# A change to a kernel

A Trainium2 kernel in Tile for eight cores. Each change is traced through the code before it is run; then its result is given, and at the end why.

## The inputs

From the reference program:

~~~python
D_MODEL = 2048
BATCH = 1
SEQ = 512
DEPTH = 1
P_DIM = 256
CHUNK = 64
MIX_WIDTH = D_MODEL
MLSTM_WIDTH = MIX_WIDTH // 2
MLSTM_HEADS = 8
MLSTM_HEAD_DIM = MLSTM_WIDTH // MLSTM_HEADS
QK_CONV = 4
POOL_WIDTH = MIX_WIDTH - MLSTM_WIDTH
POOL_WINDOWS = (2, 4, 8, 16)
POOL_GROUPS = len(POOL_WINDOWS)
POOL_GROUP_WIDTH = POOL_WIDTH // POOL_GROUPS
D_FF = 4 * D_MODEL
IN_COLS = 4 * MLSTM_WIDTH + 2 * MLSTM_HEADS + POOL_WIDTH
SPLITS = [MLSTM_WIDTH, 2 * MLSTM_WIDTH, 3 * MLSTM_WIDTH, 4 * MLSTM_WIDTH,
          4 * MLSTM_WIDTH + MLSTM_HEADS, 4 * MLSTM_WIDTH + 2 * MLSTM_HEADS]
EPS = 1e-6
kernel_name = "hybrid_mlstm_pool_stream_block"
_drawn_inputs = setup_float32
def setup_float32(seed: int = 0) -> dict:
    key = jax.random.key(0)
    ks = jax.random.split(key, 24)
    H = MLSTM_HEADS
    nrm = lambda k, shape, s: jax.random.normal(k, shape, jnp.float32) * s
    gain = lambda k, shape: 1.0 + 0.05 * jax.random.normal(k, shape, jnp.float32)
    f_bias = jnp.linspace(3.0, 6.0, H, dtype=jnp.float32)
    b_gates = jnp.concatenate([
        nrm(ks[3], (DEPTH, H), 0.1),
        f_bias[None, :] + nrm(ks[4], (DEPTH, H), 0.1)], axis=-1)
    return {
        "x": nrm(ks[0], (BATCH, SEQ, D_MODEL), 1.0),
        "p": nrm(ks[1], (DEPTH, BATCH, SEQ, P_DIM), 1.0),
        "w_in": nrm(ks[2], (DEPTH, D_MODEL, IN_COLS), D_MODEL ** -0.5),
        "b_gates": b_gates,
        "w_qk_conv": nrm(ks[5], (DEPTH, QK_CONV, 2 * MLSTM_WIDTH), QK_CONV ** -0.5),
        "g_mlstm": gain(ks[6], (DEPTH, MLSTM_WIDTH)),
        "w_pool": nrm(ks[7], (DEPTH, POOL_GROUPS, POOL_GROUP_WIDTH, POOL_GROUP_WIDTH), POOL_GROUP_WIDTH ** -0.5),
        "pool_scale": gain(ks[8], (DEPTH, POOL_WIDTH)),
        "w_out": nrm(ks[9], (DEPTH, MIX_WIDTH, D_MODEL), MIX_WIDTH ** -0.5),
        "g_mix_pre": gain(ks[10], (DEPTH, D_MODEL)),
        "g_mix_post": gain(ks[11], (DEPTH, D_MODEL)),
        "w_ff1": nrm(ks[12], (DEPTH, D_MODEL, D_FF), D_MODEL ** -0.5),
        "w_ff2": nrm(ks[13], (DEPTH, D_FF, D_MODEL), D_FF ** -0.5),
        "g_ff_pre": gain(ks[14], (DEPTH, D_MODEL)),
        "g_ff_post": gain(ks[15], (DEPTH, D_MODEL)),
        "w_ple_proj": nrm(ks[16], (DEPTH, P_DIM, D_MODEL), P_DIM ** -0.5),
        "w_ple_gate": nrm(ks[17], (DEPTH, D_MODEL, D_MODEL), D_MODEL ** -0.5),
        "g_ple_gate": gain(ks[18], (DEPTH, D_MODEL)),
        "g_ple_post": gain(ks[19], (DEPTH, D_MODEL)),
    }
def setup_float32(seed=0):
    import zlib
    import numpy as np
    out = dict(_drawn_inputs(seed))
    spreads = {}
    factors = {'g_mlstm': 3.085, 'g_ple_gate': 5.804}
    for name, (base, spread) in spreads.items():
        noise = np.random.default_rng([zlib.crc32(name.encode()), seed]).standard_normal(out[name].shape)
        drawn = base * np.exp(spread * noise) if base else spread * noise
        out[name] = __import__('jax').numpy.asarray(drawn.astype(out[name].dtype))
    for name, factor in factors.items():
        out[name] = (out[name] * factor).astype(out[name].dtype)
    return out
def setup_inputs():
    return {k: jnp.asarray(v).astype(jnp.bfloat16) for k, v in setup_float32(0).items()}
~~~

## The kernel

This version passes the check below.

~~~python
import numpy as np
import ml_dtypes
import concourse.bass as bass
import concourse.tile as tile
from concourse import mybir
BF = mybir.dt.bfloat16
F32 = mybir.dt.float32
ACT = mybir.ActivationFunctionType
ALU = mybir.AluOpType
ALL8 = ("core_a", "core_b", "hbm")
EPS = 1e-6
D = 2048
GRP = [list(range(8))]
KORD = [kt for f in range(2) for kt in range(16) if (kt % 4) // 2 == f]
WINDOWS = (2, 4, 8, 16)
def input_shard_spec():
    return {
        "w_ff1": (None, None, ALL8),
        "w_ff2": (None, ALL8, None),
    }
def const_f32():
    i = np.arange(128)
    ident = np.eye(128, dtype=np.float32)
    tri = np.concatenate([(i[:, None] <= i[None, :]).astype(np.float32), np.ones((128, 128), np.float32)], 1)
    grp = ((i[:, None] % 32) == (i[None, :] % 32)).astype(np.float32) / D
    return np.concatenate([ident, tri, grp], 1)
def const_bf():
    i = np.arange(128)
    ident = np.eye(128, dtype=np.float32)
    mask = np.where(i[:, None] <= i[None, :], 0.0, -1e30).astype(np.float32)
    j = np.arange(32)
    sel = [((j[None, :] // 16 == t) & (j[None, :] % 16 == i[:, None] % 16)).astype(np.float32) for t in range(2)]
    return np.concatenate([ident, mask] + sel, 1).astype(ml_dtypes.bfloat16)
def pool_table():
    i = np.arange(128)
    tabs = []
    for c in range(8):
        w = WINDOWS[c // 2]
        d = i[None, :] - i[:, None]
        band = ((d >= 0) & (d < w)).astype(np.float64)
        eye = np.eye(128)
        first = band / np.minimum(i + 1, w)[None, :] - eye
        diag = band / w - eye
        off = ((d + 128 >= 0) & (d + 128 < w)).astype(np.float64) / w
        tabs.append(np.concatenate([first, diag, off], 1))
    return np.concatenate(tabs, 0).astype(ml_dtypes.bfloat16)
def kernel(tc, ins, outs):
    nc = tc.nc
    out = outs[0]
    pid = nc.partition_id()
    PE, V, S, G, SP = nc.tensor, nc.vector, nc.scalar, nc.gpsimd, nc.sync
    cf_d = nc.inline_tensor(const_f32(), name="cf_tab")
    cb_d = nc.inline_tensor(const_bf(), name="cb_tab")
    pt_d = nc.inline_tensor(pool_table(), name="pool_tab")
    x2 = ins["x"][0]
    p2 = ins["p"][0, 0]
    w_in = ins["w_in"][0].rearrange("(kt p) c -> p kt c", p=128)
    w_out = ins["w_out"][0]
    w_ff1 = ins["w_ff1"][0].rearrange("(kt p) c -> p kt c", p=128)
    w_ff2 = ins["w_ff2"][0].rearrange("(kt p) c -> p kt c", p=128)
    w_gate = ins["w_ple_gate"][0].rearrange("(kt p) c -> p kt c", p=128)
    w_pp = ins["w_ple_proj"][0].rearrange("(kt p) c -> p kt c", p=128)
    S.preload_act_table_set("natural_log_exp_and_others")
    with (
        tc.sbuf_pool(name="fix", bufs=1) as fix,
        tc.sbuf_pool(name="reg", bufs=1) as reg,
        tc.sbuf_pool(name="wrk", bufs=2) as wrk,
        tc.sbuf_pool(name="snd", bufs=3) as sndp,
        tc.psum_pool(name="mm", bufs=4) as mmp,
        tc.psum_pool(name="tp", bufs=2) as tpp,
        tc.psum_pool(name="sm", bufs=2) as smp,
    ):
        def mm(name):
            return mmp.tile([128, 512], F32, name=name, tag="mm")
        def sm(shape, name):
            return smp.tile(shape, F32, name=name, tag="sm")
        KB = 1024
        xt = [reg.tile([128, D], BF, name=f"x{i}", offset=4 * KB * i) for i in range(4)]
        xnT = [reg.tile([128, 16, 256], BF, name=f"xnT{h}", offset=16 * KB + 8 * KB * h) for h in range(2)]
        wqk = reg.tile([128, 16, 256], BF, name="wqk", offset=32 * KB)
        wnat = reg.tile([128, 16, 400], BF, name="wnat", offset=40 * KB)
        junk = reg.tile([128, D], BF, name="junk", offset=40 * KB + 12800)
        FT0 = 40 * KB + 12800 + 4096
        wpp = reg.tile([128, 2, D], BF, name="wpp", offset=FT0)
        WO0 = FT0 + 8 * KB
        wop = reg.tile([128, 2, D], BF, name="wop", offset=WO0)
        F10 = WO0 + 8 * KB
        wf1 = reg.tile([128, 16, 1024], BF, name="wf1", offset=F10)
        cf = fix.tile([128, 512], F32, name="cf")
        cb = fix.tile([128, 320], BF, name="cb")
        rows = fix.tile([48, 128], BF, name="rows")
        rows2 = fix.tile([16, 128], BF, name="rows2")
        bg = fix.tile([128, 16], BF, name="bg")
        gml = fix.tile([128, 128], BF, name="gml")
        ptab = fix.tile([128, 3, 128], BF, name="ptab")
        wpl = fix.tile([128, 256], BF, name="wpl")
        woh = fix.tile([128, D], BF, name="woh")
        xo = [fix.tile([128, 512], BF, name=f"xo{h}") for h in range(2)]
        po = [fix.tile([32, 256], BF, name=f"po{h}") for h in range(2)]
        gbc = {g: fix.tile([128, 512], BF, name="bc_" + g) for g in ("g_mix_post", "g_ff_post", "g_ple_post")}
        V.memset(rows2[:], 0.0)
        for lt in range(4):
            SP.dma_start(out=xt[lt][:], in_=x2[128 * lt:128 * lt + 128, :])
        S.dma_start(out=cb[:], in_=cb_d[:, :])
        S.dma_start(out=rows[0:16, :], in_=ins["g_mix_pre"][0].rearrange("(r c) -> r c", c=128))
        S.dma_start(out=rows[16:32, :], in_=ins["g_ff_pre"][0].rearrange("(r c) -> r c", c=128))
        S.dma_start(out=rows[32:48, :], in_=ins["g_ple_gate"][0].rearrange("(r c) -> r c", c=128))
        G.dma_start(out=cf[:], in_=cf_d[:, :])
        for j in range(2):
            SP.dma_start(out=wqk[:, :, 128 * j:128 * j + 128], in_=w_in[:, :, bass.ds(pid * 128 + 1024 * j, 128)])
        G.dma_start(out=rows2[0:4, :], in_=ins["w_qk_conv"][0][:, bass.ds(pid * 128, 128)])
        G.dma_start(out=rows2[4:8, :], in_=ins["w_qk_conv"][0][:, bass.ds(pid * 128 + 1024, 128)])
        G.dma_start(
            out=rows2[8:10, :],
            in_=ins["pool_scale"][0].rearrange("(r c) -> r c", c=128)[bass.ds((pid // 2) * 2, 2), :],
        )
        G.dma_start(out=bg[:], in_=ins["b_gates"][0:1, :].to_broadcast([128, 16]))
        G.dma_start(out=gml[:], in_=ins["g_mlstm"][0:1, bass.ds(pid * 128, 128)].to_broadcast([128, 128]))
        G.dma_start(out=ptab[:], in_=pt_d[bass.ds(pid * 128, 128), :].rearrange("p (a b) -> p a b", a=3))
        G.dma_start(out=wpl[:], in_=ins["w_pool"][0].rearrange("g c d -> (g c) d")[bass.ds(pid * 128, 128), :])
        for h in range(2):
            for n in range(4):
                G.dma_start(out=xo[h][32 * n:32 * n + 32, :], in_=x2[bass.ds(pid * 32 + 256 * h, 32), 512 * n:512 * n + 512])
            G.dma_start(out=po[h][:], in_=p2[bass.ds(pid * 32 + 256 * h, 32), :])
        for gname in gbc:
            for n in range(4):
                G.dma_start(out=gbc[gname][32 * n:32 * n + 32, :], in_=ins[gname][0:1, 512 * n:512 * n + 512].to_broadcast([32, 512]))
        SP.dma_start(out=wnat[:, :, 0:128], in_=w_in[:, :, bass.ds(pid * 128 + 2048, 128)])
        SP.dma_start(out=wnat[:, :, 128:144], in_=w_in[:, :, 4096:4112])
        SP.dma_start(out=wnat[:, :, 144:272], in_=w_in[:, :, bass.ds(pid * 128 + 4112, 128)])
        SP.dma_start(out=wnat[:, :, 272:400], in_=w_in[:, :, bass.ds(pid * 128 + 3072, 128)])
        SP.dma_start(out=wop[:], in_=w_out[bass.ds((pid // 2) * 256 + 1024, 256), :].rearrange("(k p) c -> p k c", p=128))
        SP.dma_start(out=woh[:], in_=w_out[bass.ds(pid * 128, 128), :])
        SP.dma_start(out=wpp[:], in_=w_pp)
        for q in range(4):
            SP.dma_start(out=wf1[:, 4 * q:4 * q + 4, :], in_=w_ff1[:, 4 * q:4 * q + 4, :])
        identb, maskb = cb[:, 0:128], cb[:, 128:256]
        sel = [cb[:, 256:288], cb[:, 288:320]]
        identf, trif, grpf = cf[:, 0:128], cf[:, 128:384], cf[:, 384:512]
        onesq = fix.tile([128, 128], F32, name="onesq")
        V.memset(onesq[:], 1.0)
        epst = fix.tile([128, 1], F32, name="epst")
        V.memset(epst[:], EPS)
        gT = fix.tile([128, 48], F32, name="gT")
        gT2 = fix.tile([128, 16], F32, name="gT2")
        def cols1():
            gps = tpp.tile([128, 48], BF, name="gps", tag="tp")
            PE.transpose(gps[:], rows[:], cb[0:48, 0:48])
            V.tensor_copy(gT[:], gps[:])
        def cols2():
            gps = tpp.tile([128, 16], BF, name="gps2", tag="tp")
            PE.transpose(gps[:], rows2[:], cb[0:16, 0:16])
            V.tensor_copy(gT2[:], gps[:])
        def rsqrt_col(dst, src, scale):
            S.activation(dst, src, ACT.Ln, bias=epst[:], scale=scale)
            S.activation(dst, dst, ACT.Exp, scale=-0.5)
        xss = fix.tile([128, 4], F32, name="xss")
        xrs = fix.tile([128, 4], F32, name="xrs")
        xng = fix.tile([128, 4], F32, name="xng")
        RB = [wrk.tile([128, 256], F32, name=f"RB{h}", tag="rl") for h in range(2)]
        def x_tr(lt, b, eng):
            h, l2 = lt // 2, lt % 2
            tp = tpp.tile([128, 8, 128], BF, name="xtp", tag="tp")
            for k in range(8):
                PE.transpose(tp[:, k, :], xt[lt][:, (8 * b + k) * 128:(8 * b + k) * 128 + 128], identb)
            dst = xnT[h][:, 8 * b:8 * b + 8, l2 * 128:l2 * 128 + 128]
            if eng is V:
                V.tensor_tensor(dst, tp[:], gT[:, 8 * b:8 * b + 8].unsqueeze(2).to_broadcast([128, 8, 128]), ALU.mult)
            else:
                for k in range(8):
                    S.activation(dst[:, k, :], tp[:, k, :], ACT.Copy, scale=gT[:, 8 * b + k:8 * b + k + 1])
        def x_sq(lt):
            S.activation(junk[:], xt[lt][:], ACT.Square, accum_out=xss[:, lt:lt + 1])
        def x_rstd(h):
            c = slice(2 * h, 2 * h + 2)
            rsqrt_col(xrs[:, c], xss[:, c], 1.0 / D)
            G.tensor_scalar(xng[:, c], xrs[:, c], -1.0, None, ALU.mult)
        def x_diag(h):
            dg = wrk.tile([128, 2, 128], F32, name="dg", bufs=1)
            for l2 in range(2):
                V.tensor_scalar(dg[:, l2, :], identf, xrs[:, 2 * h + l2:2 * h + l2 + 1], None, ALU.mult)
            return dg
        def x_bcast(h, dg):
            ps = sm([128, 256], "rbp")
            PE.matmul(ps[:], lhsT=onesq[:], rhs=dg[:].rearrange("p a b -> p (a b)"), start=True, stop=True)
            S.activation(RB[h][:], ps[:], ACT.Copy)
        qkr = fix.tile([128, 2, 3 + 512], F32, name="qkr")
        V.memset(qkr[:, :, 0:3], 0.0)
        qkT = fix.tile([128, 2, 512], BF, name="qkT")
        v1 = fix.tile([128, 4, 129], BF, name="v1")
        V.memset(v1[:, :, 128:129], 1.0)
        un = fix.tile([128, 4, 128], BF, name="un")
        acol = fix.tile([128, 4], F32, name="acol")
        carry = fix.tile([1, 2], F32, name="carry")
        Wp = fix.tile([128, D], BF, name="Wp")
        r1 = [fix.tile([128, 4, 2, 512], BF, name=f"rcv{h}") for h in range(2)]
        hna = [fix.tile([128, 8, 512], BF, name=f"hna{h}") for h in range(2)]
        go = [wrk.tile([128, 2, 128], F32, name=f"go{h}", bufs=1) for h in range(2)]
        gcol = [wrk.tile([128, 2, 2], F32, name=f"gcol{h}", bufs=1) for h in range(2)]
        def qk_mm(h, j):
            qk = mm("qk")
            for kt in range(16):
                PE.matmul(qk[:, 0:256], lhsT=wqk[:, kt, 128 * j:128 * j + 128], rhs=xnT[h][:, kt, :],
                          start=(kt == 0), stop=(kt == 15))
            return qk
        def conv_a(h, j, qk):
            c0 = 256 * h
            V.tensor_tensor(qkr[:, j, 3 + c0:3 + c0 + 256], qk[:, 0:256], RB[h][:], ALU.mult)
            zs = wrk.tile([128, 2, 256], F32, name="zs", tag="zs")
            z, sg = zs[:, 0, :], zs[:, 1, :]
            w0 = 4 * j
            V.tensor_scalar(z, qkr[:, j, c0 + 3:c0 + 259], gT2[:, w0 + 3:w0 + 4], None, ALU.mult)
            for k in range(3):
                V.scalar_tensor_tensor(z, qkr[:, j, c0 + k:c0 + k + 256], gT2[:, w0 + k:w0 + k + 1], z, ALU.mult, ALU.add)
            S.activation(sg, z, ACT.Exp, scale=-1.0)
            G.tensor_scalar(sg, sg, 1e18, 1.0, ALU.min, ALU.add)
            return h, j, z, sg
        def conv_b(h, j, z, sg):
            S.activation(sg, sg, ACT.Ln)
            S.activation(sg, sg, ACT.Exp, scale=-1.0)
            G.tensor_tensor(qkT[:, j, 256 * h:256 * h + 256], z, sg, ALU.mult)
        def vg_mm(lt):
            h, l2 = lt // 2, lt % 2
            pn = mm("pn")
            for kt in range(16):
                PE.matmul(pn[:, 0:144], lhsT=xnT[h][:, kt, 128 * l2:128 * l2 + 128], rhs=wnat[:, kt, 0:144],
                          start=(kt == 0), stop=(kt == 15))
            return pn
        def gates(h, pns):
            gt = wrk.tile([128, 2, 16], F32, name="gt")
            for l2 in range(2):
                V.scalar_tensor_tensor(gt[:, l2, :], pns[l2][:, 128:144], xrs[:, 2 * h + l2:2 * h + l2 + 1], bg[:], ALU.mult, ALU.add)
            V.tensor_copy(gcol[h][:, :, 1:2], gt[:, :, bass.ds(pid + 8, 1)])
            V.tensor_copy(gcol[h][:, :, 0:1], gt[:, :, bass.ds(pid, 1)])
            ax = wrk.tile([128, 2], F32, name="ax")
            lf = wrk.tile([128, 2], F32, name="lf")
            S.activation(ax[:], gcol[h][:, :, 1], ACT.Abs)
            S.activation(ax[:], ax[:], ACT.Exp, scale=-1.0)
            S.activation(ax[:], ax[:], ACT.Ln, bias=1.0)
            for l2 in range(2):
                lt = 2 * h + l2
                S.activation(v1[:, lt, 0:128], pns[l2][:, 0:128], ACT.Copy, scale=xrs[:, lt:lt + 1])
            V.scalar_tensor_tensor(lf[:], gcol[h][:, :, 1], 0.0, ax[:], ALU.min, ALU.subtract)
            return lf
        def uo_mm(lt):
            h, l2 = lt // 2, lt % 2
            pn = mm("pn")
            for kt in range(16):
                PE.matmul(pn[:, 0:256], lhsT=xnT[h][:, kt, 128 * l2:128 * l2 + 128], rhs=wnat[:, kt, 144:400],
                          start=(kt == 0), stop=(kt == 15))
            return pn
        def uo_post(lt, pn):
            h, l2 = lt // 2, lt % 2
            V.tensor_scalar(un[:, lt, :], pn[:, 0:128], xrs[:, lt:lt + 1], None, ALU.mult)
            g = go[h][:, l2, :]
            S.activation(g, pn[:, 128:256], ACT.Exp, scale=xng[:, lt:lt + 1])
            G.tensor_scalar(g, g, 1e18, 1.0, ALU.min, ALU.add)
            S.activation(g, g, ACT.Ln)
            S.activation(g, g, ACT.Exp, scale=-1.0)
            G.tensor_tensor(g, g, gml[:], ALU.mult)
        hT = [fix.tile([128, 2, 8, 16], BF, name=f"hT{h}") for h in range(2)]
        pT = [fix.tile([128, 2, 8, 16], BF, name=f"pT{h}") for h in range(2)]
        def perm_dst(t, l2):
            return t[:, :, 4 * l2:4 * l2 + 4, :].rearrange("p t s i -> p s t i")
        Mbs, Pts, nms, expms, hhs = [None] * 2, [None] * 2, [None] * 4, [None] * 2, [None] * 4
        def gate_rows(h, lf):
            rp = sm([1, 512], "rp")
            PE.matmul(rp[:, 0:256], lhsT=lf[:, 0:1], rhs=trif[:, 0:256], start=True, stop=False)
            PE.matmul(rp[:, 128:256], lhsT=lf[:, 1:2], rhs=trif[:, 0:128], start=False, stop=True)
            for l2 in range(2):
                PE.matmul(rp[:, 256 + 128 * l2:384 + 128 * l2], lhsT=gcol[h][:, l2, 0:1], rhs=identf, start=True, stop=True)
            brow = wrk.tile([1, 256], F32, name="brow", bufs=1)
            Mrow = wrk.tile([1, 256], F32, name="Mrow", bufs=1)
            V.tensor_scalar(brow[:], rp[:, 0:256], 0.0 if h == 0 else carry[:, 0:1], None, ALU.add)
            ar = wrk.tile([1, 256], F32, name="ar", bufs=1)
            V.tensor_tensor(ar[:], rp[:, 256:512], brow[:], ALU.subtract)
            V.tensor_tensor_scan(Mrow[:], ar[:], ar[:], 0.0 if h == 0 else carry[:, 1:2], ALU.max, ALU.max)
            nM = wrk.tile([1, 256], F32, name="nM", bufs=1)
            V.tensor_scalar(nM[:], Mrow[:], -1.0, None, ALU.mult)
            bm = wrk.tile([1, 256], F32, name="bm", bufs=1)
            V.tensor_tensor(bm[:], brow[:], Mrow[:], ALU.add)
            if h == 0:
                V.tensor_copy(carry[:, 0:1], brow[:, 255:256])
                V.tensor_copy(carry[:, 1:2], Mrow[:, 255:256])
            return ar, nM, bm
        def gate_cols(h, ar, nM, bm):
            cp = sm([128, 4], "cp")
            for l2 in range(2):
                PE.matmul(cp[:, l2:l2 + 1], lhsT=ar[:, 128 * l2:128 * l2 + 128], rhs=onesq[0:1, 0:1], start=True, stop=True)
                PE.matmul(cp[:, 2 + l2:3 + l2], lhsT=bm[:, 128 * l2:128 * l2 + 128], rhs=onesq[0:1, 0:1], start=True, stop=True)
            V.tensor_copy(acol[:, 2 * h:2 * h + 2], cp[:, 0:2])
            expms[h] = wrk.tile([128, 2], F32, name="expm")
            S.activation(expms[h][:], cp[:, 2:4], ACT.Exp, scale=-1.0)
            Mb = mm("Mb")
            PE.matmul(Mb[:, 0:256], lhsT=onesq[0:1, :], rhs=nM[:], start=True, stop=True)
            PE.matmul(Mb[:, 256:512], lhsT=onesq[0:1, :], rhs=nM[:], start=True, stop=False)
            PE.matmul(Mb[:, 256:512].rearrange("p (a b) -> p a b", a=2), lhsT=identb,
                      rhs=maskb.unsqueeze(1).to_broadcast([128, 2, 128]), start=False, stop=True)
            Mbs[h] = Mb
        def scores(h):
            c0, Mb = 256 * h, Mbs[h]
            Pts[h] = []
            for jt in range(2 * h + 2):
                W = wrk.tile([128, 256], F32, name="W")
                sp = mm("sp")
                P = wrk.tile([128, 256], BF, name=f"P{jt}", bufs=1)
                lo = 0
                if jt < 2 * h:
                    S.activation(W[:], Mb[:, 0:256], ACT.Exp, bias=acol[:, jt:jt + 1])
                elif jt == 2 * h:
                    S.activation(W[:, 0:128], Mb[:, 256:384], ACT.Exp, bias=acol[:, jt:jt + 1])
                    S.activation(W[:, 128:256], Mb[:, 128:256], ACT.Exp, bias=acol[:, jt:jt + 1])
                else:
                    lo = 128
                    S.activation(W[:, 128:256], Mb[:, 384:512], ACT.Exp, bias=acol[:, jt:jt + 1])
                PE.matmul(sp[:, lo:256], lhsT=qkT[:, 1, 128 * jt:128 * jt + 128], rhs=qkT[:, 0, c0 + lo:c0 + 256], start=True, stop=True)
                V.scalar_tensor_tensor(P[:, lo:256], sp[:, lo:256], 128.0 ** -0.5, W[:, lo:256], ALU.mult, ALU.mult)
                Pts[h].append(P)
        def numer(lt):
            h, l2 = lt // 2, lt % 2
            nm = mm("nm")
            for jt in range(lt + 1):
                PE.matmul(nm[:, 0:129], lhsT=Pts[h][jt][:, 128 * l2:128 * l2 + 128], rhs=v1[:, jt, :], start=(jt == 0), stop=(jt == lt))
            dn = wrk.tile([128, 1], F32, name="dn")
            V.scalar_tensor_tensor(dn[:], nm[:, 128:129], -1.0, expms[h][:, l2:l2 + 1], ALU.mult, ALU.max)
            V.tensor_tensor(dn[:], nm[:, 128:129], dn[:], ALU.max)
            V.reciprocal(dn[:], dn[:])
            nms[lt] = nm, dn
        def numer_b(lt):
            h, l2 = lt // 2, lt % 2
            nm, dn = nms[lt]
            ss = wrk.tile([128, 1], F32, name="hss")
            jk = wrk.tile([128, 128], BF, name="jk")
            S.activation(jk[:], nm[:, 0:128], ACT.Square, scale=dn[:], accum_out=ss[:])
            rsqrt_col(ss[:], ss[:], 1.0 / 128)
            V.tensor_tensor(ss[:], ss[:], dn[:], ALU.mult)
            hh = wrk.tile([128, 128], BF, name="hh")
            V.scalar_tensor_tensor(hh[:], nm[:, 0:128], ss[:], go[h][:, l2, :], ALU.mult, ALU.mult)
            hhs[lt] = hh
        def h_tr(lt):
            h, l2 = lt // 2, lt % 2
            tp = tpp.tile([128, 128], BF, name="htp", tag="tp")
            PE.transpose(tp[:], hhs[lt][:], identb)
            V.tensor_copy(perm_dst(hT[h], l2), tp[:].rearrange("p (s t i) -> p s t i", s=4, t=2))
        def pooling(lt):
            h, l2 = lt // 2, lt % 2
            pp = mm("pp")
            PE.matmul(pp[:, 0:128], lhsT=un[:, lt, :], rhs=ptab[:, 0 if lt == 0 else 1, :], start=True, stop=(lt == 0))
            if lt > 0:
                PE.matmul(pp[:, 0:128], lhsT=un[:, lt - 1, :], rhs=ptab[:, 2, :], start=False, stop=True)
            S.activation(perm_dst(pT[h], l2), pp[:, 0:128].rearrange("p (s t i) -> p s t i", s=4, t=2), ACT.Copy)
        def make_wt():
            tp = tpp.tile([128, 2, 128], BF, name="wtp", tag="tp")
            wT = wrk.tile([128, 2, 128], BF, name="wT")
            for k in range(2):
                PE.transpose(tp[:, k, :], wpl[:, 128 * k:128 * k + 128], identb)
                S.activation(wT[:, k, :], tp[:, k, :], ACT.Copy, scale=gT2[:, 8 + k:9 + k])
            return wT
        def make_wp(wT, n):
            ps = mm("wps")
            for k in range(2):
                PE.matmul(ps[:], lhsT=wT[:, k, :], rhs=wop[:, k, 512 * n:512 * n + 512], start=(k == 0), stop=(k == 1))
            S.activation(Wp[:, 512 * n:512 * n + 512], ps[:], ACT.Copy)
        def exchange(h, produce, stream, between=None):
            between = between or {}
            with tc.collective(replica_groups=GRP, shared_outs=[r1[h][:]], sems=1, stream=stream) as cc:
                (sem,) = cc.sems
                total = 0
                for n in range(4):
                    snd = sndp.tile([128, 2, 512], BF, name="snd")
                    for t in range(2):
                        ps = mm("ps")
                        produce(n, t, ps)
                        if n == 3:
                            S.activation(snd[:, t, 0:256], ps[:, 0:256], ACT.Copy)
                            V.tensor_copy(snd[:, t, 256:512], ps[:, 256:512])
                            total += cc.remote_dma_broadcast_einops(
                                r1[h][:, n, t, :], snd[:, t, :], remote_sem=sem,
                                rearrange="R (S i) f -> S (R i) f", sizes={"i": 16})
                        elif t == 0:
                            S.activation(snd[:, t, :], ps[:], ACT.Copy)
                        else:
                            V.tensor_copy(snd[:, t, :], ps[:])
                            total += cc.remote_dma_broadcast_einops(
                                r1[h][:, n, :, :], snd[:], remote_sem=sem,
                                rearrange="R (S i) t f -> S (R i) t f", sizes={"i": 16})
                        if 2 * n + t in between:
                            between[2 * n + t]()
                cc.wait_inc(sem, total, acquire=[r1[h][:]])
        def gather(h, mine, stream):
            with tc.collective(replica_groups=GRP, shared_outs=[hna[h][:]], sems=2, stream=stream) as cc:
                incs = [cc.remote_dma_broadcast_einops(hna[h][:, :, 256 * c:256 * c + 256], mine[:, 256 * c:256 * c + 256],
                                                       remote_sem=cc.sems[c], repeat="R p f -> S p R f") for c in range(2)]
                for c in range(2):
                    cc.wait_inc(cc.sems[c], incs[c], acquire=[hna[h][:, :, 256 * c:256 * c + 256]])
        def row_ms(src):
            jk = wrk.tile([128, 512], BF, name="rj", bufs=1)
            ss = wrk.tile([128, 1], F32, name="rss")
            S.activation(jk[:], src, ACT.Square, accum_out=ss[:])
            ps = sm([128, 1], "rps")
            PE.matmul(ps[:], lhsT=grpf, rhs=ss[:], start=True, stop=True)
            return ps
        hres = [fix.tile([128, 512], BF, name=f"hres{h}") for h in range(2)]
        hbf = [fix.tile([128, 512], BF, name=f"hbf{h}") for h in range(2)]
        st = [fix.tile([128, 8], F32, name=f"st{h}") for h in range(2)]
        def post_sum(h, gpost, mid=None):
            ps = mm("sum")
            for t in range(2):
                for n in range(4):
                    PE.matmul(ps[32 * n:32 * n + 32, :], lhsT=sel[t], rhs=r1[h][:, n, t, :], start=(t == 0), stop=(t == 1),
                              tile_position=(0, 32 * n))
            if mid:
                mid()
            ms = row_ms(ps[:])
            tmp = wrk.tile([128, 512], F32, name="tmp", tag="z", bufs=1)
            V.tensor_tensor(tmp[:], ps[:], gpost[:], ALU.mult)
            return tmp, ms
        def post_res(h, tmp, ms, resid, deferred):
            c = st[h]
            if deferred:
                S.activation(c[:, 3:4], ms[:], ACT.Ln, bias=epst[:], scale=c[:, 1:2])
                S.activation(c[:, 4:5], c[:, 3:4], ACT.Exp, scale=-0.5, bias=c[:, 2:3])
            else:
                rsqrt_col(c[:, 4:5], ms[:], 1.0)
            for f in range(2):
                w = slice(256 * f, 256 * f + 256)
                V.scalar_tensor_tensor(hbf[h][:, w], tmp[:, w], c[:, 4:5], resid[:, w], ALU.mult, ALU.add)
        def post_h(h, tmp, resid):
            V.scalar_tensor_tensor(hres[h][:], tmp[:], st[h][:, 4:5], resid, ALU.mult, ALU.add)
        def ff_stat(h):
            c, ms = st[h], row_ms(hres[h][:])
            S.activation(c[:, 0:1], ms[:], ACT.Ln, bias=epst[:], scale=1.0)
            S.activation(c[:, 1:2], c[:, 0:1], ACT.Exp, scale=-2.0)
            V.tensor_scalar(c[:, 2:3], c[:, 0:1], -1.0, None, ALU.mult)
        def gate_stat(h):
            c, ms = st[h], row_ms(hres[h][:])
            rsqrt_col(c[:, 5:6], ms[:], 1.0)
            V.tensor_scalar(c[:, 6:7], c[:, 5:6], -1.0, None, ALU.mult)
        def pre_tr(h, gcol0):
            tp = tpp.tile([128, 4, 4, 32], BF, name="hntp", tag="tp")
            hn = wrk.tile([128, 4, 4, 32], BF, name="hn")
            for f in range(2):
                for kk in (2 * f, 2 * f + 1):
                    PE.transpose(tp[:, kk, :, :].rearrange("p n t -> p (n t)"), hbf[h][:, 128 * kk:128 * kk + 128], identb)
                V.tensor_tensor(hn[:, 2 * f:2 * f + 2], tp[:, 2 * f:2 * f + 2],
                                gT[:, gcol0:gcol0 + 16].rearrange("p (n k) -> p k n", n=4)[:, 2 * f:2 * f + 2, :].unsqueeze(3).to_broadcast([128, 2, 4, 32]), ALU.mult)
            return hn
        es = [fix.tile([128, 512], F32, name=f"es{h}") for h in range(2)]
        def make_e(h):
            tp = tpp.tile([128, 2, 32], BF, name="ptp", tag="tp")
            for k in range(2):
                PE.transpose(tp[:, k, :], po[h][:, 128 * k:128 * k + 128], cb[0:32, 0:32])
            pTt = wrk.tile([128, 2, 32], BF, name="pTt")
            V.tensor_copy(pTt[:], tp[:])
            ps = mm("eps")
            for k in range(2):
                for n in range(4):
                    PE.matmul(ps[32 * n:32 * n + 32, :], lhsT=pTt[:, k, :], rhs=wpp[:, k, 512 * n:512 * n + 512],
                              start=(k == 0), stop=(k == 1), tile_position=(0, 32 * n))
            V.tensor_copy(es[h][:], ps[:])
        def out_proj(h, between=None):
            def produce(n, t, ps):
                PE.matmul(ps[:], lhsT=hT[h][:, t, :, :].rearrange("p s i -> p (s i)"), rhs=woh[:, 512 * n:512 * n + 512], start=True, stop=False)
                PE.matmul(ps[:], lhsT=pT[h][:, t, :, :].rearrange("p s i -> p (s i)"), rhs=Wp[:, 512 * n:512 * n + 512], start=False, stop=True)
            exchange(h, produce, f"s{h}", between)
        ffT = [reg.tile([128, 8, 2, 8, 16], BF, name=f"ffT{h}", offset=FT0 + 4 * KB * h) for h in range(2)]
        wf2 = [reg.tile([128, D], BF, name=f"wf2_{k}", offset=4 * KB * k) for k in range(8)]
        wg = []
        for kt in range(16):
            off = 32 * KB + 4 * KB * kt if kt < 6 else WO0 + 4 * KB * (kt - 6) if kt < 8 else F10 + 4 * KB * (kt - 8)
            wg.append(reg.tile([128, D], BF, name=f"wg{kt}", offset=off))
        loads = [(wf2[k], w_ff2[:, k, :]) for k in range(8)] + [(wg[k], w_gate[:, k, :]) for k in range(16)]
        def load_next():
            dst, src = loads.pop(0)
            S.dma_start(out=dst[:], in_=src)
        def ff1(h, ht):
            hv = hna[h][:].rearrange("p R (k n t) -> p R k n t", k=4, n=4)
            ps = mm("f1")
            for kt in KORD:
                PE.matmul(ps[:, 0:256].rearrange("p (R t) -> p R t", R=8), lhsT=wf1[:, kt, 128 * ht:128 * ht + 128],
                          rhs=hv[:, :, kt % 4, kt // 4, :], start=(kt == KORD[0]), stop=(kt == KORD[-1]))
            rl = wrk.tile([128, 256], F32, name="rl")
            S.activation(rl[:], ps[:, 0:256], ACT.Relu)
            load_next()
            rv = rl[:].rearrange("p (s t i) -> p s t i", s=8, t=2)
            V.tensor_tensor(ffT[h][:, ht, :, :, :].rearrange("p t s i -> p s t i"), rv, rv, ALU.mult)
        def ff2(h, between=None):
            def produce(n, t, ps):
                for ht in range(8):
                    PE.matmul(ps[:], lhsT=ffT[h][:, ht, t, :, :].rearrange("p s i -> p (s i)"), rhs=wf2[ht][:, 512 * n:512 * n + 512],
                              start=(ht == 0), stop=(ht == 7))
            exchange(h, produce, f"s{h}", between)
        def gate_mm(hn, ps, lo, hi):
            for kt in KORD[lo:hi]:
                for n in range(4):
                    PE.matmul(ps[32 * n:32 * n + 32, :], lhsT=hn[:, kt % 4, kt // 4, :], rhs=wg[kt][:, 512 * n:512 * n + 512],
                              start=(kt == KORD[0]), stop=(kt == KORD[-1]), tile_position=(0, 32 * n))
        def finish(h, ps):
            sg = wrk.tile([128, 512], F32, name="gsg", tag="zs")
            ws = [slice(256 * f, 256 * f + 256) for f in range(2)]
            ss = wrk.tile([128, 2], F32, name="fss")
            jk = wrk.tile([128, 512], BF, name="rj", bufs=1)
            for w in ws:
                S.activation(sg[:, w], ps[:, w], ACT.Exp, scale=st[h][:, 6:7])
                V.tensor_scalar(sg[:, w], sg[:, w], 1e18, 1.0, ALU.min, ALU.add)
            for w in ws:
                S.activation(sg[:, w], sg[:, w], ACT.Ln)
            for w in ws:
                S.activation(sg[:, w], sg[:, w], ACT.Exp, scale=-1.0)
                V.tensor_tensor(sg[:, w], sg[:, w], es[h][:, w], ALU.mult)
            for f, w in enumerate(ws):
                S.activation(jk[:, w], sg[:, w], ACT.Square, accum_out=ss[:, f:f + 1])
                V.tensor_tensor(sg[:, w], sg[:, w], gbc["g_ple_post"][:, w], ALU.mult)
            ms = sm([128, 1], "rps")
            for f in range(2):
                PE.matmul(ms[:], lhsT=grpf, rhs=ss[:, f:f + 1], start=(f == 0), stop=(f == 1))
            c = st[h][:, 7:8]
            rsqrt_col(c, ms[:], 1.0)
            for w in ws:
                V.scalar_tensor_tensor(hbf[h][:, w], sg[:, w], c, hres[h][:, w], ALU.mult, ALU.add)
            gather(h, hbf[h][:], f"s{h}")
            for f in range(2):
                for n in range(4):
                    eng = SP if n % 2 == 0 else S
                    eng.dma_start(
                        out=out[0, 256 * h:256 * h + 256, 512 * n + 256 * f:512 * n + 256 * f + 256].rearrange("(R t) f -> t R f", R=8),
                        in_=hna[h][32 * n:32 * n + 32, :, 256 * f:256 * f + 256])
        ET = mybir.EngineType
        sched = tc.manual_schedule(engines={ET.PE, ET.Activation, ET.DVE})
        sched.__enter__()
        x_sq(0)
        x_sq(1)
        cols1()
        x_tr(0, 0, V)
        x_tr(0, 1, V)
        x_rstd(0)
        x_sq(2)
        x_tr(1, 0, V)
        x_tr(1, 1, V)
        x_sq(3)
        x_rstd(1)
        dg = x_diag(0)
        x_bcast(0, dg)
        x_tr(2, 0, V)
        x_tr(2, 1, S)
        qk00 = qk_mm(0, 0)
        x_tr(3, 0, V)
        x_tr(3, 1, S)
        cols2()
        dg = x_diag(1)
        c00 = conv_a(0, 0, qk00)
        x_bcast(1, dg)
        qk01 = qk_mm(0, 1)
        conv_b(*c00)
        c01 = conv_a(0, 1, qk01)
        vA = [vg_mm(0), vg_mm(1)]
        lfA = gates(0, vA)
        conv_b(*c01)
        qk10 = qk_mm(1, 0)
        rowsA = gate_rows(0, lfA)
        qk11 = qk_mm(1, 1)
        gate_cols(0, *rowsA)
        pn = uo_mm(0)
        scores(0)
        c10 = conv_a(1, 0, qk10)
        uo_post(0, pn)
        pn = uo_mm(1)
        uo_post(1, pn)
        numer(0)
        numer(1)
        numer_b(0)
        numer_b(1)
        wT = make_wt()
        conv_b(*c10)
        c11 = conv_a(1, 1, qk11)
        vB = [vg_mm(2), vg_mm(3)]
        pooling(0)
        pooling(1)
        for n in range(4):
            make_wp(wT, n)
        h_tr(0)
        h_tr(1)
        lfB = gates(1, vB)
        conv_b(*c11)
        out_proj(0)
        rowsB = gate_rows(1, lfB)
        pn = uo_mm(2)
        uo_post(2, pn)
        gate_cols(1, *rowsB)
        pn = uo_mm(3)
        scores(1)
        uo_post(3, pn)
        A = post_sum(0, gbc["g_mix_post"])
        post_res(0, *A, xo[0][:], False)
        hn = pre_tr(0, 16)
        gather(0, hn[:].rearrange("p k n t -> p (k n t)"), "s0")
        post_h(0, A[0], xo[0][:])
        numer(2)
        numer(3)
        numer_b(2)
        numer_b(3)
        pooling(2)
        pooling(3)
        h_tr(2)
        h_tr(3)
        out_proj(1)
        make_e(0)
        make_e(1)
        ff_stat(0)
        for ht in range(8):
            ff1(0, ht)
            if ht == 1:
                A = post_sum(1, gbc["g_mix_post"])
                post_res(1, *A, xo[1][:], False)
            if ht == 2:
                hn = pre_tr(1, 16)
                gather(1, hn[:].rearrange("p k n t -> p (k n t)"), "s1")
                post_h(1, A[0], xo[1][:])
            if ht == 4:
                ff_stat(1)
        for ht in range(8):
            ff1(1, ht)
        ff2(0, {k: load_next for k in range(8)})
        keep = {}
        def b0():
            keep["A"] = post_sum(0, gbc["g_ff_post"])
            post_res(0, *keep["A"], hres[0][:], True)
        def b1():
            keep["hn"] = pre_tr(0, 32)
            post_h(0, keep["A"][0], hres[0][:])
        def b2():
            gate_stat(0)
        ff2(1, {2: b0, 3: b1, 5: b2})
        gA, gB = mm("gate"), mm("gate")
        gate_mm(keep["hn"], gA, 0, 8)
        A = post_sum(1, gbc["g_ff_post"], lambda: gate_mm(keep["hn"], gA, 8, 11))
        gate_mm(keep["hn"], gA, 11, 16)
        post_res(1, *A, hres[1][:], True)
        hn = pre_tr(1, 32)
        post_h(1, A[0], hres[1][:])
        gate_mm(hn, gB, 0, 4)
        gate_stat(1)
        gate_mm(hn, gB, 4, 16)
        finish(0, gA)
        finish(1, gB)
        sched.__exit__(None, None, None)
~~~

## The check

Each version is built for the chip and then run in the instruction-level simulator with its race detector on. The run must end, and the outputs must be finite and agree with the reference within bounds. A version can fail by a data race, a semaphore race, a deadlock, NaN or inf, wrong values, a read of memory that it has not written, or a refusal by the build. The simulator fills memory that was never written with NaN and refuses most reads of bytes that still belong to an earlier tile. Tile gives a tile its slot at its first write; tiles of one tag take their slots in the order in which the code first writes them, while other ready work may be reordered; a deadlock over slots is found when the kernel is built.

## Change 1, to the kernel above

~~~diff
--- before.py
+++ after.py
@@ -30,7 +30,8 @@
     mask = np.where(i[:, None] <= i[None, :], 0.0, -1e30).astype(np.float32)
     j = np.arange(32)
     sel = [((j[None, :] // 16 == t) & (j[None, :] % 16 == i[:, None] % 16)).astype(np.float32) for t in range(2)]
-    return np.concatenate([ident, mask] + sel, 1).astype(ml_dtypes.bfloat16)
+    exp4 = (i[:, None] == i[None, :] // 32).astype(np.float32)
+    return np.concatenate([ident, mask] + sel + [exp4], 1).astype(ml_dtypes.bfloat16)
 def pool_table():
     i = np.arange(128)
     tabs = []
@@ -87,7 +88,8 @@
         F10 = WO0 + 8 * KB
         wf1 = reg.tile([128, 16, 1024], BF, name="wf1", offset=F10)
         cf = fix.tile([128, 512], F32, name="cf")
-        cb = fix.tile([128, 320], BF, name="cb")
+        cb = fix.tile([128, 448], BF, name="cb")
+        grow = reg.tile([4, 3, 512], BF, name="grow", offset=40 * KB + 12800)
         rows = fix.tile([48, 128], BF, name="rows")
         rows2 = fix.tile([16, 128], BF, name="rows2")
         bg = fix.tile([128, 16], BF, name="bg")
@@ -118,22 +120,23 @@
         G.dma_start(out=gml[:], in_=ins["g_mlstm"][0:1, bass.ds(pid * 128, 128)].to_broadcast([128, 128]))
         G.dma_start(out=ptab[:], in_=pt_d[bass.ds(pid * 128, 128), :].rearrange("p (a b) -> p a b", a=3))
         G.dma_start(out=wpl[:], in_=ins["w_pool"][0].rearrange("g c d -> (g c) d")[bass.ds(pid * 128, 128), :])
-        for h in range(2):
-            for n in range(4):
-                G.dma_start(out=xo[h][32 * n:32 * n + 32, :], in_=x2[bass.ds(pid * 32 + 256 * h, 32), 512 * n:512 * n + 512])
-            G.dma_start(out=po[h][:], in_=p2[bass.ds(pid * 32 + 256 * h, 32), :])
-        for gname in gbc:
-            for n in range(4):
-                G.dma_start(out=gbc[gname][32 * n:32 * n + 32, :], in_=ins[gname][0:1, 512 * n:512 * n + 512].to_broadcast([32, 512]))
         SP.dma_start(out=wnat[:, :, 0:128], in_=w_in[:, :, bass.ds(pid * 128 + 2048, 128)])
         SP.dma_start(out=wnat[:, :, 128:144], in_=w_in[:, :, 4096:4112])
         SP.dma_start(out=wnat[:, :, 144:272], in_=w_in[:, :, bass.ds(pid * 128 + 4112, 128)])
         SP.dma_start(out=wnat[:, :, 272:400], in_=w_in[:, :, bass.ds(pid * 128 + 3072, 128)])
-        SP.dma_start(out=wop[:], in_=w_out[bass.ds((pid // 2) * 256 + 1024, 256), :].rearrange("(k p) c -> p k c", p=128))
-        SP.dma_start(out=woh[:], in_=w_out[bass.ds(pid * 128, 128), :])
-        SP.dma_start(out=wpp[:], in_=w_pp)
-        for q in range(4):
-            SP.dma_start(out=wf1[:, 4 * q:4 * q + 4, :], in_=w_ff1[:, 4 * q:4 * q + 4, :])
+        small = [(grow[:, i, :], ins[g].rearrange("o (n f) -> (o n) f", n=4)) for i, g in enumerate(gbc)]
+        for h in range(2):
+            small += [(xo[h][32 * n:32 * n + 32, :], x2[bass.ds(pid * 32 + 256 * h, 32), 512 * n:512 * n + 512]) for n in range(4)]
+        small += [(po[h][:], p2[bass.ds(pid * 32 + 256 * h, 32), :]) for h in range(2)]
+        big = [(wop[:], w_out[bass.ds((pid // 2) * 256 + 1024, 256), :].rearrange("(k p) c -> p k c", p=128)),
+               (woh[:], w_out[bass.ds(pid * 128, 128), :]), (wpp[:], w_pp)]
+        big += [(wf1[:, 4 * q:4 * q + 4, :], w_ff1[:, 4 * q:4 * q + 4, :]) for q in range(4)]
+        for dst, src in big:
+            SP.dma_start(out=dst, in_=src)
+            for _ in range(3):
+                if small:
+                    dst, src = small.pop(0)
+                    SP.dma_start(out=dst, in_=src)
         identb, maskb = cb[:, 0:128], cb[:, 128:256]
         sel = [cb[:, 256:288], cb[:, 288:320]]
         identf, trif, grpf = cf[:, 0:128], cf[:, 128:384], cf[:, 384:512]
@@ -213,9 +216,9 @@
             for k in range(3):
                 V.scalar_tensor_tensor(z, qkr[:, j, c0 + k:c0 + k + 256], gT2[:, w0 + k:w0 + k + 1], z, ALU.mult, ALU.add)
             S.activation(sg, z, ACT.Exp, scale=-1.0)
-            G.tensor_scalar(sg, sg, 1e18, 1.0, ALU.min, ALU.add)
             return h, j, z, sg
         def conv_b(h, j, z, sg):
+            V.tensor_scalar(sg, sg, 1e18, 1.0, ALU.min, ALU.add)
             S.activation(sg, sg, ACT.Ln)
             S.activation(sg, sg, ACT.Exp, scale=-1.0)
             G.tensor_tensor(qkT[:, j, 256 * h:256 * h + 256], z, sg, ALU.mult)
@@ -254,7 +257,9 @@
             V.tensor_scalar(un[:, lt, :], pn[:, 0:128], xrs[:, lt:lt + 1], None, ALU.mult)
             g = go[h][:, l2, :]
             S.activation(g, pn[:, 128:256], ACT.Exp, scale=xng[:, lt:lt + 1])
-            G.tensor_scalar(g, g, 1e18, 1.0, ALU.min, ALU.add)
+        def uo_b(lt):
+            g = go[lt // 2][:, lt % 2, :]
+            V.tensor_scalar(g, g, 1e18, 1.0, ALU.min, ALU.add)
             S.activation(g, g, ACT.Ln)
             S.activation(g, g, ACT.Exp, scale=-1.0)
             G.tensor_tensor(g, g, gml[:], ALU.mult)
@@ -333,6 +338,10 @@
             jk = wrk.tile([128, 128], BF, name="jk")
             S.activation(jk[:], nm[:, 0:128], ACT.Square, scale=dn[:], accum_out=ss[:])
             rsqrt_col(ss[:], ss[:], 1.0 / 128)
+            nms[lt] = nm, dn, ss
+        def numer_c(lt):
+            h, l2 = lt // 2, lt % 2
+            nm, dn, ss = nms[lt]
             V.tensor_tensor(ss[:], ss[:], dn[:], ALU.mult)
             hh = wrk.tile([128, 128], BF, name="hh")
             V.scalar_tensor_tensor(hh[:], nm[:, 0:128], ss[:], go[h][:, l2, :], ALU.mult, ALU.mult)
@@ -349,6 +358,10 @@
             if lt > 0:
                 PE.matmul(pp[:, 0:128], lhsT=un[:, lt - 1, :], rhs=ptab[:, 2, :], start=False, stop=True)
             S.activation(perm_dst(pT[h], l2), pp[:, 0:128].rearrange("p (s t i) -> p s t i", s=4, t=2), ACT.Copy)
+        def make_gain(i, gname):
+            ps = mm("gps3")
+            PE.matmul(ps[:], lhsT=cb[0:4, 320:448], rhs=grow[:, i, :], start=True, stop=True)
+            S.activation(gbc[gname][:], ps[:], ACT.Copy)
         def make_wt():
             tp = tpp.tile([128, 2, 128], BF, name="wtp", tag="tp")
             wT = wrk.tile([128, 2, 128], BF, name="wT")
@@ -560,36 +573,46 @@
         rowsA = gate_rows(0, lfA)
         qk11 = qk_mm(1, 1)
         gate_cols(0, *rowsA)
+        wT = make_wt()
         pn = uo_mm(0)
         scores(0)
-        c10 = conv_a(1, 0, qk10)
         uo_post(0, pn)
         pn = uo_mm(1)
+        c10 = conv_a(1, 0, qk10)
+        uo_b(0)
         uo_post(1, pn)
         numer(0)
         numer(1)
         numer_b(0)
-        numer_b(1)
-        wT = make_wt()
+        uo_b(1)
         conv_b(*c10)
         c11 = conv_a(1, 1, qk11)
-        vB = [vg_mm(2), vg_mm(3)]
+        numer_c(0)
+        numer_b(1)
+        make_wp(wT, 0)
+        make_wp(wT, 1)
         pooling(0)
         pooling(1)
-        for n in range(4):
-            make_wp(wT, n)
+        numer_c(1)
+        vB = [vg_mm(2)]
         h_tr(0)
         h_tr(1)
+        make_wp(wT, 2)
+        make_wp(wT, 3)
+        conv_b(*c11)
+        vB.append(vg_mm(3))
         lfB = gates(1, vB)
-        conv_b(*c11)
         out_proj(0)
         rowsB = gate_rows(1, lfB)
         pn = uo_mm(2)
         uo_post(2, pn)
         gate_cols(1, *rowsB)
         pn = uo_mm(3)
+        make_gain(0, "g_mix_post")
+        uo_b(2)
         scores(1)
         uo_post(3, pn)
+        uo_b(3)
         A = post_sum(0, gbc["g_mix_post"])
         post_res(0, *A, xo[0][:], False)
         hn = pre_tr(0, 16)
@@ -599,11 +622,15 @@
         numer(3)
         numer_b(2)
         numer_b(3)
+        numer_c(2)
+        numer_c(3)
         pooling(2)
         pooling(3)
         h_tr(2)
         h_tr(3)
         out_proj(1)
+        make_gain(1, "g_ff_post")
+        make_gain(2, "g_ple_post")
         make_e(0)
         make_e(1)
         ff_stat(0)
~~~

### Trace

1. The hunks, in order.
 - `const_bf` gains `exp4`, 128 columns.
 - `cb` grows from 320 to 448 columns. A new tile `grow`, [4, 3, 512] BF, is placed in pool `reg` at offset `40 * KB + 12800`.
 - The gpsimd loads of `xo`, `po` and `gbc` go. Lists `small` and `big` are issued on `SP`, three small ones after each big one, and `grow` replaces the direct `gbc` loads.
 - The clamp `min 1e18, +1` in `conv_a` moves to `V` in `conv_b`. The one in `uo_post` moves to `V` in a new `uo_b`.
 - `numer_b` splits into `numer_b` and `numer_c`; `nms[lt]` becomes a triple.
 - `make_gain` is new: one matmul into an `mm` bank and a ScalarE copy to `gbc`.
 - The main order changes around both halves; three `make_gain` calls are added.

2. The table: the width is 128 + 128 + 32 + 32 + 128 = 448, which matches `cb = fix.tile([128, 448], BF, name="cb")`. `sel` still sits at 256:288 and 288:320, so `exp4` is 320:448. The growth is 256 bytes per partition; `grow` lies inside the range that `junk` already occupies, so no space sum is needed.

3. `make_gain` arithmetic: `lhsT=cb[0:4, 320:448]` is [4, 128] and `rhs=grow[:, i, :]` is [4, 512], both BF at partition 0. Output row m is the sum over i of (i == m // 32) times `grow[i]`, that is `grow[m // 32]`. Rows 32n to 32n + 31 receive columns 512n onward of the gain, as the removed broadcasts gave. The 512 fp32 output columns fill one 2 KiB bank. `start=True, stop=True` opens and closes the group, and values pass through 1.0 times a bf16 value. Legal and right.

4. The load lists: `small` has 3 + 8 + 2 = 13 entries. `big` has 3 + 4 = 7, giving room for 21. Trip 0 issues `wop`, then the three `grow` rows; trip 1 `woh`, then `xo[0]` n = 0..2; trip 4 `wf1` q = 1, then the last entry, `po[1]`. Nothing is dropped. `enumerate(gbc)` gives g_mix_post 0, g_ff_post 1, g_ple_post 2, matching the three `make_gain` calls. The access pattern `o (n f) -> (o n) f` yields [4, 512]. Closed.

5. Clamps: does any reader run before its clamp? In `conv_b` the line `V.tensor_scalar(sg, sg, 1e18, 1.0, ALU.min, ALU.add)` precedes Ln. Each `conv_a` has one `conv_b`: c00, c01, c10, c11. `uo_b(0)` to `uo_b(3)` are each called once, after the matching `uo_post` and before the `numer_c` that reads `go`. The operands are fp32 SBUF. `zs` has 2 slots; c10 takes one after c00's readers, c11 the other, and both are consumed before `gsg` needs one. Closed.

6. The split of `numer`: `numer` stores a pair, `numer_b` reads a pair and stores a triple, `numer_c` reads a triple. `hss` has two slots. In the first half numer_b(0), numer_c(0), numer_b(1), numer_c(1) run; in the second, b(2), b(3), c(2), c(3) hold exactly two. `hh` has two slots, and hh0 and hh1 are both live until `h_tr`. Closed.

7. Bank slots of tag `mm`, 4 of them. Before scores(0), qk10, qk11, Mb and uo pn0 are live. Can sp0 ever get a bank? The ScalarE exponentials of scores(0) read Mb into two `W` slots without needing `sp`, so Mb is released and sp0 takes it; sp1 follows once DVE has read sp0. uo pn1 then takes what sp1 or pn0 frees, and conv_a(1, 0) frees qk10. nm0 and nm1 with qk11 make three; wps0 takes the fourth, and wps1 needs qk11, freed by conv_a(1, 1), earlier in DVE order. pp0, pp1 and vg_mm(2) follow numer_c(0) and numer_c(1). In scores(1), Mb and pn3 stay, and `gps3` is freed by its copy, leaving two for `sp`. No cycle here.

8. Now the overlay. `junk = reg.tile([128, D], BF, name="junk", offset=40 * KB + 12800)` covers bytes 53760 to 57855. `grow` is 3 × 512 × 2 = 3072 bytes per partition, 53760 to 56831. Every byte of `grow` is inside `junk`. The two are different tiles in one pool, so they cannot both own the bytes.

9. Which is written first? `grow` is written by the `small` loop, `SP.dma_start(out=dst, in_=src)`, in setup. It comes after four `xt`, two `wqk`, four `wnat` loads and `wop` on the same queue, reads DRAM inputs only, and has no producer on chip. `junk` is first written by `x_sq(0)`: `S.activation(junk[:], xt[lt][:], ACT.Square, ...)`, which comes later in the code and must await the completion of the `xt[0]` DMA. The Trainium skill's DMA page gives issue about 50 ns of sequencer dispatch and puts most of a roughly 2 µs fixed cost in the completion. Eleven earlier issues therefore fit before `xt[0]` lands, and `grow` takes the bytes first.

10. When does `grow` let go? Its last reader is the matmul in `make_gain(2, "g_ple_post")`, after `out_proj(1)`. `junk` then must wait for that before `x_sq(0)` may write. But PE, Activation and DVE are inside `tc.manual_schedule(engines={ET.PE, ET.Activation, ET.DVE})`, so `x_sq(0)` is first on ScalarE in that section. Everything behind it waits: `xss`, `xrs`, `RB`, the exponentials, the `snd` copies and the copies of `make_gain` itself. The PE cannot reach `make_gain(2)`, since `x_bcast`, the conv and the gates all need `xrs`. The ring is: x_sq(0) waits for release of `grow`; release waits for make_gain(2); make_gain(2) waits for x_sq(0).

11. Could the opposite order save it? If `junk` were given its bytes first, the `grow` loads would wait for `x_sq(3)`, which needs only `xt` loads issued earlier on SP; that would run, merely delaying SP. It needs the Square on ScalarE to be placed before three DMAs that come earlier in the code and are ready without any data. SP is not among the manual engines, so this is possible, but nothing in the code orders it so. The existing overlay of `wg[5]` (53248 to 57343) on these bytes is different: its load comes in `ff1(1, ...)`, after the last use of both tiles.

12. Remaining places: `gbc` is written only by `make_gain`, with index 0 before the first `post_sum(0, ...)` and the others before `ff2`. No collective or semaphore count changes. These close.

13. Ranking: the only fault found is the slot cycle between `grow` and `junk`, met when the schedule is built, before any value is computed. It is near certain given the code order of the first writes; only a schedule that places the Squares before ready DMAs would escape. The forecast is a deadlock over memory found in the build.

Verdict before the run: it deadlocks (chance of passing: 17 in 100).

### Result

The version deadlocked.

~~~text
concourse.bass_interp.DeadlockException: Deadlock detected!
Tile junk_131 (needed by I-263, InstActivation from kernel.py::176) is waiting for a slot of tag 'offset=53760 bytes=4096 bufs=1 align_bytes=32' of pool 'reg' (bufs=1); live tiles on the bytes of that tag's free slots: grow_137.
If tiles on the same bytes must be live at the same time, give one of them other bytes, for example with offset= or a larger ring window.
Core 0, ins I-264, InstActivation from kernel.py::176 deadlocked waiting for instruction I-263, InstActivation from kernel.py::176 to complete in instruction I-264
Core 0, ins I-288, InstActivation from kernel.py::158 deadlocked waiting for instruction I-263, InstActivation from kernel.py::176 to complete in instruction I-288
Core 0, ins I-288, InstActivation from kernel.py::158 deadlocked waiting for instruction I-264, InstActivation from kernel.py::176 to complete in instruction I-288
Core 0, ins I-289, InstActivation from kernel.py::159 deadlocked waiting for instruction I-288, InstActivation from kernel.py::158 to complete in instruction I-289
Core 0, ins I-290, InstTensorScalarPtr from kernel.py::180 deadlocked waiting for instruction I-289, InstActivation from kernel.py::159 to complete in instruction I-290
Core 0, ins I-291, InstActivation from kernel.py::176 deadlocked waiting for instruction I-264, InstActivation from kernel.py::176 to complete in instruction I-291
Core 0, ins I-291, InstActivation from kernel.py::176 deadlocked waiting for instruction I-289, InstActivation from kernel.py::159 to start in instruction I-291
Core 0, ins I-313, InstActivation from kernel.py::158 deadlocked waiting
~~~

## Trying a fix

Steps 8 to 10 found it: `grow_137` holds the bytes at offset 53760 that `junk_131` needs at I-263, the first `x_sq`. The `grow` loads can follow `x_sq(3)` in the code; a separate tile of 3072 bytes would overfill SBUF by the padded sum.

~~~diff
--- before.py
+++ after.py
@@ -125,5 +125,5 @@
         SP.dma_start(out=wnat[:, :, 144:272], in_=w_in[:, :, bass.ds(pid * 128 + 4112, 128)])
         SP.dma_start(out=wnat[:, :, 272:400], in_=w_in[:, :, bass.ds(pid * 128 + 3072, 128)])
-        small = [(grow[:, i, :], ins[g].rearrange("o (n f) -> (o n) f", n=4)) for i, g in enumerate(gbc)]
+        small = []
         for h in range(2):
             small += [(xo[h][32 * n:32 * n + 32, :], x2[bass.ds(pid * 32 + 256 * h, 32), 512 * n:512 * n + 512]) for n in range(4)]
@@ -552,4 +552,6 @@
         x_tr(1, 1, V)
         x_sq(3)
+        for i, gname in enumerate(gbc):
+            SP.dma_start(out=grow[:, i, :], in_=ins[gname].rearrange("o (n f) -> (o n) f", n=4))
         x_rstd(1)
         dg = x_diag(0)
~~~

Overlapping tiles placed by offset keep their first writes in program order, so `junk` owns the bytes until `x_sq(3)` ends and `grow` follows. The Squares need only `xt`. `wg[5]` is written in `ff1(1, 5)`, after `make_gain(2, "g_ple_post")`. The ten entries left in `small` still fit the 21 places, and no byte is added. What remains is a second fault that the deadlock hid, perhaps in the reordered bank use. Chance of passing: 87 in 100.

The patched version passed the check.

The run confirms the cure in the simulator's check; the patched version was not run on a chip. The patch gives up only the early issue of the three `grow` loads. Placing the `grow` loads after `x_sq(3)` matters only while both tiles keep these bytes. The rejected separate tile was never run: the padded sum, about 211424 bytes per partition, would become 214496, above about 208 KiB.

## Why change 1 failed

Of tiles placed by offset that overlap, Tile keeps the first writes in program order, and each waits for the last use of the tiles written earlier on its bytes. The setup loop puts `grow` ahead of `x_sq(0)`, so the order is fixed by the code.

Before the change `junk` had bytes 53760 to 57855 to itself until `wg[5]`, whose load comes long after the Squares; the gains went straight into `gbc`, in pool `fix`.

On a chip. The build stops while the instructions are being ordered, so no program exists and nothing reaches a chip.

The trace in hindsight. The forecast was right, and steps 8 and 10 hold. Step 9 reaches the right order by the wrong route: it weighs issue time against DMA completion, where program order of the first writes decides. For the same reason step 11's "so this is possible" is false, and so is the escape in step 13: the code orders the two tiles, with `grow` first.

Step 7 says "uo pn1 then takes what sp1 or pn0 frees" and "conv_a(1, 0) frees qk10" without following the ScalarE order; its finding of no cycle there agrees with the patched version, which leaves those lines alone.

One sentence of step 7 is false: "pp0, pp1 and vg_mm(2) follow numer_c(0) and numer_c(1)". `pooling(0)` and `pooling(1)` stand before `numer_c(1)`, so nm1 may still hold its bank when pp0 and pp1 are written; only `vg_mm(2)` follows both. The other three banks are enough, since the ScalarE copies free wps0, wps1, pp0 and pp1. Step 2 gives the place of `grow` as a reason to sum no space, which says nothing of the 256 bytes that `cb` adds in pool `fix`; the patched version keeps that width and builds. Neither slip touches the verdict.

To carry over. When a new tile is laid by `offset=` over an existing tile's bytes, compare the first writes of both in program order: if any use of the earlier-written tile depends on the other tile's first writer, the slots form a cycle.
